# Modulated block: two gated feed-forwards around a state-space and gated-MLP mixer

A Trainium2 kernel in Tile, and a series of changes to it. Each change is traced through the code, then its result is given.

Most weights arrive through `raw` (seven slots of tag `raw`); most of these, but not the modulation weights, are cut into a high and a low float32r part, and `mm3` accumulates three products per operand pair in PSUM. Pools `gp`, `dp` and `mp` give tags `gu`, `dn` and `mi` four, two and two tiles of [P, 512] F32; the Trainium skill's page "PSUM — Partial Sum Buffer" gives a bank 2 KiB per partition and eight banks, so all eight are in use. The opening transposes the inputs, computes the row norms (`total`, `root`, `spread`) and the first modulation vectors (`first_mods`, `mod_take`), and then `run` walks `tasks`, fetching loads two tasks ahead and spending credit on the `side` queue. Most SBUF work tiles share the tag `slot` with 70 slots. Data dependencies, slot releases, the first-write order within each tag and the pins of instructions passed to `tc.keep_in_program_order` order the work.

## The inputs

The reference program's inputs, by name, type and shape:

~~~text
x: float32 [1, 256, 2048]
c: float32 [1, 2048]
ctx: float32 [1, 256, 2048]
c_ctx: float32 [2048]
w_mod: float32 [1, 2048, 18432]
b_mod: float32 [1, 18432]
norm_ffn1: float32 [1, 2048]
ffn1_w_gate: float32 [1, 2048, 5504]
ffn1_w_up: float32 [1, 2048, 5504]
ffn1_w_down: float32 [1, 5504, 2048]
norm_mix: float32 [1, 2048]
w_in: float32 [1, 2048, 4640]
conv_w: float32 [1, 5, 1536]
conv_b: float32 [1, 1536]
dt_bias: float32 [1, 2, 16]
a_log: float32 [1, 2, 16]
d_skip: float32 [1, 16]
ssd_norm_g: float32 [1, 1024]
gmlp_norm_g: float32 [1, 1024]
gmlp_norm_b: float32 [1, 1024]
gmlp_w_s: float32 [1, 8, 128, 128]
gmlp_b_s: float32 [1, 8, 128]
w_out: float32 [1, 2048, 2048]
norm_ffn2: float32 [1, 2048]
ffn2_w_gate: float32 [1, 2048, 5504]
ffn2_w_up: float32 [1, 2048, 5504]
ffn2_w_down: float32 [1, 5504, 2048]
norm_final: float32 [2048]
~~~

## The kernel

This version passes the check below. Parts that the changes do not touch are left out, as marked.

~~~python
from collections import deque
from contextlib import ExitStack
import concourse.bass as bass
import concourse.tile as tile
from concourse import mybir
from concourse.masks import make_identity
from concourse._compat import with_exitstack
F32 = mybir.dt.float32
F32R = mybir.dt.float32r
AF = mybir.ActivationFunctionType
ALU = mybir.AluOpType
PSUM = bass.MemoryType.PSUM
P = 128
D = 2048
KT = D // P
KP = KT // 2
DFF = 5504
FT = DFF // P
TX = 256
T = 512
A_DIM = 1024
SSD = 1024
NH = 16
EPS = 1e-6
# ... lines 25 to 27 left out
NSLOT = 70
EARLY = 10
@with_exitstack
def tile_block(ctx: ExitStack, tc: tile.TileContext, a, out: bass.AP):
    nc = tc.nc
    cp = ctx.enter_context(tc.tile_pool(name="cp", bufs=1))
    sp = ctx.enter_context(tc.tile_pool(name="sp", bufs=NSLOT))
    rp = ctx.enter_context(tc.tile_pool(name="rp", bufs=7))
    wp = ctx.enter_context(tc.tile_pool(name="wp", bufs=3))
    gp = ctx.enter_context(tc.tile_pool(name="gp", bufs=4, space=PSUM))
    dp = ctx.enter_context(tc.tile_pool(name="dp", bufs=2, space=PSUM))
    mp = ctx.enter_context(tc.tile_pool(name="mp", bufs=2, space=PSUM))
    count = [0]
    def uid(s):
        count[0] += 1
        return f"{s}_{count[0]}"
    def slot(shape, dt=F32, n="s"):
        return sp.tile(shape, dt, tag="slot", name=uid(n))
    def const(shape, n, dt=F32):
        return cp.tile(shape, dt, tag=n, name=n)
    def small(t, src):
        nc.gpsimd.dma_start(t, src)
    def raw(shape, src):
        t = rp.tile(shape, F32, tag="raw", name=uid("raw"))
        nc.sync.dma_start(t, src)
        return t
    def split(src, shape):
        hi = wp.tile(shape, F32R, tag="hi", name=uid("hi"))
        lo = wp.tile(shape, F32R, tag="lo", name=uid("lo"))
# ... lines 57 to 64 left out
    def loaded(shape, src):
        return lambda: split(raw(shape, src), shape)
    def loaded1(w, k0, nk, c0, n):
        def f():
            return parts_of(raw([P, nk, n], krows(w, k0, nk, c0, n)), nk, n)
        return f
# ... lines 71 to 78 left out
    def bank():
        return gp.tile([P, 512], F32, tag="gu", name=uid("gu"))
    def dbank():
        return dp.tile([P, 512], F32, tag="dn", name=uid("dn"))
    def mbank():
        return mp.tile([P, 512], F32, tag="mi", name=uid("mi"))
    def mm3(ps, w, x, first, last):
        wh, wl = w
        xh, xl = x
        nc.tensor.matmul(ps, lhsT=wh, rhs=xh, start=first, stop=False)
        nc.tensor.matmul(ps, lhsT=wh, rhs=xl, start=False, stop=False)
        nc.tensor.matmul(ps, lhsT=wl, rhs=xh, start=False, stop=last)
    def krows(w, k0, nk, c0, n):
        return w[k0 * P:(k0 + nk) * P, c0:c0 + n].rearrange("(k p) n -> p k n", p=P)
    tt = nc.vector.tensor_tensor
# ... lines 94 to 124 left out
    for q in range(4):
        for i in range(4):
            t = slot([P, 512], n="xin")
            src = (a["x"] if i < 2 else a["ctx"])[0]
            nc.sync.dma_start(t, src[(i % 2) * P:(i % 2 + 1) * P, q * 512:(q + 1) * 512])
            xin[i, q] = t
            if q and vectors and i % 2:
                nc.sync.dma_start(*vectors.pop(0))
    for dst, src in vectors:
        nc.sync.dma_start(dst, src)
    ident = const([P, P], "ident")
    make_identity(nc, ident)
# ... lines 137 to 147 left out
        return m
    LE = mask("LE", 1, -1, ALU.is_ge)
    LT = mask("LT", 1, -1, ALU.is_gt)
    GE = mask("GE", -1, 1, ALU.is_ge)
    GT = mask("GT", -1, 1, ALU.is_gt)
    tasks = []
    side = deque()
    credit = [0.0]
    def add(load, mm, steps=0, budget=0.0):
        tasks.append([load, mm, [], steps, budget])
    def then(f):
        tasks[-1][2].append(f)
    def work(budget):
        credit[0] = min(credit[0], 3.0) + budget
        while side and credit[0] > 0:
            cost, f = side.popleft()
            credit[0] -= cost
            f()
    def staged(items, lag=1):
        for t in range(len(items) + lag * (max(len(i) for i in items) - 1)):
            for j in range(len(items)):
                if j <= t and (t - j) % lag == 0 and (t - j) // lag < len(items[j]):
                    side.append(items[j][(t - j) // lag])
    def run():
        ready = deque()
        n = 0
        for t in range(len(tasks)):
            while n < len(tasks) and n <= t + 2:
                ready.append(tasks[n][0] and tasks[n][0]())
                n += 1
            load, mm, after, steps, budget = tasks[t]
            mm(ready.popleft())
            for f in after:
                f()
            step(steps)
            work(budget)
    XT = [slot([P, 2, TX], n="xt") for _ in range(KP)]
    XC = [slot([P, 2, TX], n="xc") for _ in range(KP)]
    def xpair(kp, v):
        return (XT if v == 0 else XC)[kp]
    def xcol(k, v):
        return xpair(k // 2, v)[:, k % 2, :]
    def rstd(r, src, n):
        ts(r, src, 1.0 / n, EPS, op0=ALU.mult, op1=ALU.add)
        act(r, r, AF.Sqrt)
        nc.vector.reciprocal(r, r)
    root_of_one = const([P, 1], "root_of_one")
    def root_table():
        tc.keep_in_program_order(act(root_of_one, ones[:, 0:1], AF.Sqrt))
    def rstd_rows(sums, nt):
        st = {}
        def total():
            ps = mbank()
            for j, pieces in enumerate(sums()):
                for i, x in enumerate(pieces):
                    nc.tensor.matmul(ps[:, j:j + 1], lhsT=x, rhs=ones[:, 0:1], start=(i == 0), stop=(i == len(pieces) - 1))
            st["ps"] = ps
        def root():
            r = slot([P, nt], n="r")
            rstd(r, st["ps"][:, 0:nt], D)
            dg = st["dg"] = slot([P, nt, P], n="dg")
            tt(dg, ident.unsqueeze(1).broadcast_to([P, nt, P]), r.unsqueeze(2).broadcast_to([P, nt, P]), op=ALU.mult)
        def spread():
            ps = mbank()
            nc.tensor.matmul(ps[:, 0:nt * P], lhsT=ones, rhs=st["dg"], start=True, stop=True)
            R = st["R"] = slot([P, nt * P], n="R")
            nc.scalar.copy(R, ps[:, 0:nt * P])
        return st, [(0.0, total), (1.0, root), (0.0, spread)]
    acc = []
    for kp in range(KP):
        for v in range(2):
            ps = bank()
            for k in range(2):
                for i in range(2):
                    kx = 2 * kp + k
                    nc.tensor.transpose(ps[:, k * TX + i * P:k * TX + (i + 1) * P],
                                        xin[2 * v + i, kx // 4][:, (kx % 4) * P:(kx % 4 + 1) * P], ident)
            x = xpair(kp, v)
            (nc.vector.tensor_copy if kp % 2 == 0 or v == 0 else nc.scalar.copy)(x, ps.rearrange("p (k t) -> p k t", k=2))
            sq = slot([P, 2, TX], n="sq")
            act(sq, x, AF.Square)
            if kp == 0:
                acc.append(sq)
            else:
                (ptt if v else tt)(acc[v], acc[v], sq, op=ALU.add)
    hh, hl = [], []
    def h_new():
# ... lines 235 to 239 left out
    def modulated(kp, vs, R, G, S, mul):
        st = {}
        a0, a1 = vs[0] * TX, (vs[-1] + 1) * TX
        def scale():
            for v in vs:
                st[v] = slot([P, 2, TX], n="xr")
                mul(st[v], xpair(kp, v), R(v).unsqueeze(1).broadcast_to([P, 2, TX]), op=ALU.mult)
        def affine():
            for i in range(2):
                k = 2 * kp + i
                t = st["t", i] = slot([P, a1 - a0], n="t")
                for v in vs:
                    act(t[:, v * TX - a0:(v + 1) * TX - a0], st[v][:, i, :], AF.Identity, scale=G(k, v), bias=S(k, v))
        def parts():
            for i in range(2):
                k = 2 * kp + i
                t, h = st["t", i], hh[k][:, a0:a1]
                nc.vector.tensor_copy(h, t)
                tt(hl[k][:, a0:a1], t, h.bitcast(F32), op=ALU.subtract)
        return [(0.0, scale), (0.1, affine), (1.06 * len(vs), parts)]
    vt = const([P, 272], "vt")
    def small_turn():
        vps = mbank()
        nc.tensor.transpose(vps[:, 0:n1], v1[0:n1, :], ident[0:n1, 0:n1])
        nc.tensor.transpose(vps[:, 128:204], v2[0:76, :], ident[0:76, 0:76])
        nc.tensor.transpose(vps[:, 256:384], v3, ident)
        nc.vector.tensor_copy(vt[:, 0:n1], vps[:, 0:n1])
        nc.vector.tensor_copy(vt[:, n1:n1 + 76], vps[:, 128:204])
        nc.vector.tensor_copy(vt[:, n1 + 76:], vps[:, 256:384])
    def vec(n, j, k=1):
        return vt[:, off[n] + j:off[n] + j + k]
    def convw(w, j):
        return vt[:, n1 + w * 12 + j:n1 + w * 12 + j + 1]
    def bmod(part, t, n):
        s = part * KT + t
        s = n1 + 76 + s if s < 128 else n1 + 60 + s - 128
        return vt[:, s:s + n]
    wmod = a["w_mod"][0].rearrange("(p j) n -> p j n", j=KT)
    MOD = [const([P, KT, 2 if p_ < 5 else 1], f"mod{p_}") for p_ in range(9)]
    def mod_load(part, tp, j0):
        n0 = part * D + tp * 256
        return wmod[:, j0:j0 + 4, n0:n0 + 256]
    def gemv(ps, w, j0, pin=None):
        for i in range(4):
            mm = nc.tensor.matmul(
                ps[32 * i:32 * i + 32, :], lhsT=sc[:, j0 + i, :], rhs=w(i),
                start=(j0 == 0), stop=(j0 == KT - 4),
            )
            if pin:
                pin(mm)
    def mod_take(ps, parts):
        st = {}
        def copy():
            st["m"] = slot([P, 512], n="m")
            nc.vector.tensor_copy(st["m"], ps)
        def turn():
            pt = mbank()
            for i in range(4):
                nc.tensor.transpose(pt[:, i * P:(i + 1) * P], st["m"][:, i * P:(i + 1) * P], ident)
            for i, (part, tp) in enumerate(parts):
                dst = MOD[part][:, 2 * tp:2 * tp + 2, :]
                nc.vector.tensor_reduce(
                    out=dst,
                    in_=pt[:, i * 256:(i + 1) * 256].rearrange("p (t g w) -> p t w g", g=4, w=32)[:, :, 0:2, :],
                    axis=mybir.AxisListType.X, op=ALU.add,
                )
                tt(dst, dst, bmod(part, 2 * tp, 2).unsqueeze(2).broadcast_to([P, 2, 2]), op=ALU.add)
        return copy, turn
    def scale_of(part, n, k0=0, k1=KT):
        m = MOD[part][:, k0:k1, :]
        stt(m, m, 1.0, vec(n, k0, k1 - k0).unsqueeze(2).broadcast_to([P, k1 - k0, m.shape[2]]),
            op0=ALU.add, op1=ALU.mult)
    def column(part):
        return lambda k, v: MOD[part][:, k, v:v + 1]
    def background():
        late = deque()
        for tp in range(0, KP, 2):
            ps = mbank()
            parts = ((2, tp), (2, tp + 1))
            for i in range(2):
                for j0 in range(0, KT, 4):
# ... lines 321 to 324 left out
                    yield
            copy, turn = mod_take(ps, parts)
            copy()
            late.append(turn)
        late.popleft()()
        ts(MOD[2], MOD[2], 0.5, None, op0=ALU.mult)
        def close(accs, dst, bias):
            st = {}
            def total():
                ps = mbank()
                for g in range(4):
                    nc.tensor.matmul(ps[32 * g:32 * g + 32, :], lhsT=ones[:, 0:32], rhs=accs[g], start=True, stop=True)
                st["m"] = slot([P, 512], n="m")
                nc.scalar.copy(st["m"], ps)
            def turn():
                pt = mbank()
                for i in range(4):
                    nc.tensor.transpose(pt[:, i * P:(i + 1) * P], st["m"][:, i * P:(i + 1) * P], ident)
                tt(dst, pt.rearrange("p (t g w) -> p g t w", g=4, w=32)[:, :, :, 0], bias, op=ALU.add)
            return total, turn
        for p_ in (3, 4, 6, 7, 5, 8):
            nv = 2 if p_ < 5 else 1
            for q0 in range(0, 4, 4 // nv):
                accs = []
                for q in range(q0, q0 + 4 // nv):
                    acc = [slot([P, 512], n="macc") for _ in range(nv)]
                    accs += acc
                    n0 = p_ * D + q * 512
                    for j0 in range(0, KT, 2):
                        w = raw([P, 2, 512], wmod[:, j0:j0 + 2, n0:n0 + 512])
                        for i in range(2):
                            for v in range(nv):
                                s = sc[:, j0 + i, v:v + 1]
                                if j0 + i == 0:
                                    ts(acc[v], w[:, 0, :], s, None, op0=ALU.mult)
                                else:
                                    stt(acc[v], w[:, i, :], s, acc[v], op0=ALU.mult, op1=ALU.add)
                        if late:
                            late.popleft()()
                        yield
                if nv == 1:
                    dst = MOD[p_][:, :, 0].rearrange("p (g t) -> p g t", g=4)
                    bias = bmod(p_, 0, KT).rearrange("p (g t) -> p g t", g=4)
                else:
                    dst = MOD[p_][:, 4 * q0:4 * q0 + 8, :].rearrange("p (c t) v -> p c v t", c=2)
                    bias = bmod(p_, 4 * q0, 8).rearrange("p (c t) -> p c t", c=2).unsqueeze(2).broadcast_to([P, 2, 2, 4])
                    dst, bias = dst, bias
                late.extend(close(accs, dst, bias))
        while late:
            late.popleft()()
        ts(MOD[8], MOD[8], 0.5, None, op0=ALU.mult)
        scale_of(4, "norm_mix")
        scale_of(7, "norm_ffn2")
    bg = background()
    def step(n=1):
        for _ in range(n):
            next(bg, None)
    wg, wu, wd = (a["ffn1_w_" + n][0] for n in ("gate", "up", "down"))
    h_new()
    N0 = 3
    def first_mods(kp):
        ps = mbank()
        def piece(i, part, j0):
            w = raw([P, 4, 256], mod_load(part, kp, j0))
            return lambda: gemv(ps[:, i * 256:(i + 1) * 256], lambda x: w[:, x, :], j0, tc.keep_in_program_order)
        pieces = [piece(i, part, j0) for i, part in enumerate((1, 0)) for j0 in range(0, KT, 4)]
        return pieces, mod_take(ps, ((1, kp), (0, kp)))
    def first_mods_now(kp):
        pieces, take = first_mods(kp)
        for f in pieces:
            f()
        return take
    take = first_mods_now(0)
    R0, pieces = rstd_rows(lambda: [[acc[j // 2][:, i, (j % 2) * P:(j % 2 + 1) * P] for i in range(2)] for j in range(4)], 4)
    def first_h(kp, take, copied=False):
        scale, affine, parts = modulated(
            kp, (0, 1), lambda v: R0["R"][:, v * TX:(v + 1) * TX], column(1), column(0), ptt)
        if not copied:
            take[0]()
        scale[1]()
        take[1]()
        scale_of(1, "norm_ffn1", 2 * kp, 2 * kp + 2)
        affine[1]()
        parts[1]()
    pieces[0][1]()
    small_turn()
    for cost, f in pieces[1:]:
        f()
    first_h(0, take)
    first_h(1, first_mods_now(1))
    g0 = []
    def first_cols(kp, n, w):
        def mm(hl_):
            hi, lo = hl_
            if not g0:
                g0.extend([bank() for _ in range(4)] + [dbank() for _ in range(2)])
            for i in range(2):
                k = 2 * kp + i
                for t in range(N0):
                    c = slice(t * P, (t + 1) * P)
                    mm3(g0[n * N0 + t], (hi[:, i, c], lo[:, i, c]), (hh[k], hl[k]), k == 0, k == KT - 1)
                    for f in between.get((kp, n, i * N0 + t), ()):
                        f()
        def before(hl_):
            if n == 0 and kp + 2 < KP:
                weave(kp)
            mm(hl_)
        add(loaded([P, 2, N0 * P], krows(w, 2 * kp, 2, 0, N0 * P)), before)
    between = {}
    def weave(kp):
        pieces, take = first_mods(kp + 2)
        for j, f in enumerate(pieces):
            at = [0, 1, 3, 4, 6, 7, 9, 10][j]
            between.setdefault((kp, at // 6, at % 6), []).append(f)
        between.setdefault((kp, 1, 5), []).append(take[0])
        between.setdefault((kp + 1, 0, 1), []).append(lambda: first_h(kp + 2, take, True))
    def gated(dst, g, u):
        s = slot([P, T], n="sg")
        act(s, g, AF.Silu)
        tt(s, s, u, op=ALU.mult)
        h = slot([P, T], F32R, n="ah")
        l = slot([P, T], F32R, n="al")
        nc.scalar.copy(h, s)
        tt(l, s, h.bitcast(F32), op=ALU.subtract)
        dst.append((h, l))
    for kp in range(KP):
        for n, w in enumerate((wg, wu)):
            first_cols(kp, n, w)
    def pair(m, dst, steps):
        ps = {}
        def unit(n, w, k0):
            def mm(hl_):
                hi, lo = hl_
                if k0 == 0:
                    ps[n] = [bank(), bank()]
                for i in range(4):
                    k = k0 + i
                    for t in range(2):
                        c = slice(t * P, (t + 1) * P)
                        mm3(ps[n][t], (hi[:, i, c], lo[:, i, c]), (hh[k], hl[k]), k == 0, k == KT - 1)
            add(loaded([P, 4, 256], krows(w, k0, 4, m * P, 256)), mm, steps)
        for n, w in enumerate((wg, wu)):
            for k0 in range(0, KT, 4):
                unit(n, w, k0)
        for t in range(2):
            then(lambda t=t: gated(dst, ps[0][t], ps[1][t]))
    def down(m0, n, act_t, vs, after=lambda dg: None, steps=1, budget=0.0):
        a0, a1 = vs[0] * TX, (vs[-1] + 1) * TX
        def fold(d, ps):
            for v in vs:
                x = xcol(d, v)
                stt(x, ps[:, v * TX:(v + 1) * TX], MOD[2][:, d, v:v + 1], x, op0=ALU.mult, op1=ALU.add)
        def unit(dg, st, f0, fn):
            def mm(hl_):
                hi, lo = hl_
                if f0 == 0:
                    st.extend([(dbank if dg % 2 else bank)() for _ in range(2)])
                for dd in range(2):
                    c = slice(dd * P, (dd + 1) * P)
                    for i in range(fn):
                        f = f0 + i
                        h, l = act_t[f]
                        mm3(st[dd][:, a0:a1], (hi[:, i, c], lo[:, i, c]), (h[:, a0:a1], l[:, a0:a1]), f == 0, f == n - 1)
# ... lines 488 to 504 left out
        def chain():
            R, pieces = rstd_rows(lambda: [[st["acc"][:, i, j * P:(j + 1) * P] for i in range(2)] for j in range(2)], 2)
            side.extend(pieces)
            staged([modulated(kp, (v,), lambda _: R["R"], column(4), column(3), ptt) for kp in range(KP)])
# ... lines 509 to 532 left out
    win = a["w_in"][0]
    def tok_block(w, r0, c0, n, lh, ll, ks, pss, new, budget=2.0, lag=0):
        late = deque()
        nk = len(ks)
        def mms(idx, hi, lo, c):
            cs = slice(c * P, (c + 1) * P)
            k = ks[idx]
            mm3(pss[c][:, 0:n], (lh(k)[:, cs], ll(k)[:, cs]), (hi, lo), idx == 0, idx == nk - 1)
        def flush(cnt):
            while late and cnt:
                mms(*late.popleft())
                cnt -= 1
        def unit(u, un):
            def mm(hl_):
                if u == 0:
                    pss.extend([new() for _ in range(2)])
                if not lag:
                    hi, lo = hl_
                    hl_ = [(hi[:, i, :], lo[:, i, :]) for i in range(un)]
                for i in range(un):
                    mms(u + i, *hl_[i], 0)
                    late.append((u + i, *hl_[i], 1))
                    if len(late) > lag:
                        flush(1)
# ... lines 557 to 561 left out
    KS = list(range(KT))
    hk = (lambda k: hh[k]), (lambda k: hl[k])
    def proj(c0, func, n, dst):
        pss = []
        tok_block(win, 0, c0, 512, hk[0], hk[1], KS, pss, bank)
        def take(c):
            t = slot([P, 512], n=n)
            act(t, pss[c], func)
            dst.append(t)
# ... lines 571 to 577 left out
        def mm(hl_):
            hi, lo = hl_
            if k == 0:
                pbc.extend([bank()[:, 0:w] for w in (T, T, TX, TX)] + [dbank()[0:32, :]])
            for t, (ps, w) in enumerate(zip(pbc, (T, T, TX, TX, T))):
                c = slice(t * P, t * P + ps.shape[0])
                mm3(ps, (hi[:, c], lo[:, c]), (hh[k][:, 0:w], hl[k][:, 0:w]), k == 0, k == KT - 1)
# ... lines 585 to 588 left out
    DT = const([P, 4, 32], "DT")
    AA = const([P, 4, 32], "AA")
    EX = const([P, 4, 96], "EX")
    DTE = const([P, 4, 32], "DTE")
    def dt_chain():
        st = {}
        def take():
            st["dts"] = slot([32, T], n="dts")
            nc.vector.tensor_copy(st["dts"], pbc[4])
            act(alog_bc, alog_bc, AF.Exp)
        def turn():
            pt = mbank()
            for i in range(4):
                nc.tensor.transpose(pt[:, i * 32:(i + 1) * 32], st["dts"][:, i * P:(i + 1) * P], ident[0:32, 0:32])
            xb = st["xb"] = slot([P, 4, 32], n="xb")
            tt(xb, pt[:, 0:P].rearrange("p (i h) -> p i h", h=32), bias_bc.unsqueeze(1).broadcast_to([P, 4, 32]), op=ALU.add)
            ee = st["ee"] = slot([P, 4, 32], n="ee")
            act(ee, xb, AF.Abs)
            act(ee, ee, AF.Exp, scale=-1.0)
        def plus():
            xb, ee = st["xb"], st["ee"]
            uu = slot([P, 4, 32], n="uu")
            ts(uu, ee, 1.0, None, op0=ALU.add)
            act(DT, uu, AF.Ln)
            cr = slot([P, 4, 32], n="cr")
            ts(cr, uu, -1.0, None, op0=ALU.add)
            tt(cr, ee, cr, op=ALU.subtract)
            nc.vector.reciprocal(uu, uu)
            tt(cr, cr, uu, op=ALU.mult)
            ts(xb, xb, 0.0, None, op0=ALU.max)
            tt(cr, cr, xb, op=ALU.add)
            tt(DT, DT, cr, op=ALU.add)
            stt(AA, DT, -1.0, alog_bc.unsqueeze(1).broadcast_to([P, 4, 32]), op0=ALU.mult, op1=ALU.mult)
        def sums():
            pe = mbank().rearrange("p (i c) -> p i c", i=4)
            af, ab = AA[:, :, 0:16], AA[:, :, 16:32]
            for o, w, m_, r_ in ((0, 16, GT, af), (16, 16, LT, ab), (64, 16, LE, af), (80, 16, GE, ab), (32, 32, ones, AA)):
                nc.tensor.matmul(pe[:, :, o:o + w], lhsT=m_, rhs=r_, start=True, stop=True)
            act(EX, pe[:, :, 0:96], AF.Exp)
            tt(DTE, DT, EX[:, :, 0:32], op=ALU.mult)
        return [(0.6, take), (0.4, turn), (2.4, plus), (0.2, sums)]
    def hb(v, n=8, w=64):
        return v.unsqueeze(2).broadcast_to([P, n, w])
    def dec(s, c, d, g):
        o = 32 + d * 16 + g * 8
        return hb(EX[:, s * 2 + c, o:o + 8])
# ... lines 635 to 640 left out
    BT = slot([P, 2, TX], n="BT")
    CT = slot([P, 2, TX], n="CT")
    def conv(j, pss, n):
        ns = 1 if j >= 10 else 2
        x, y = slot([P, ns, TX], n="cx"), slot([P, ns, TX], n="cy")
        def take():
            nc.scalar.copy(x, pss[n].rearrange("p (s t) -> p s t", s=ns))
            act(y, x, AF.Identity, scale=convw(2, j), bias=vec("conv_b", j))
        def taps():
            for q in (0, 1, 3, 4):
                o = q - 2
                d0, d1 = max(0, -o), TX - max(0, o)
                stt(y[:, :, d0:d1], x[:, :, d0 + o:d1 + o], convw(q, j), y[:, :, d0:d1], op0=ALU.mult, op1=ALU.add)
            if j >= 10:
                act(CT[:, j - 10, :], y[:, 0, :], AF.Silu)
                return
            if j >= 8:
                act(BT[:, j - 8, :], y[:, 0, :], AF.Silu)
            act(y, y, AF.Silu)
        def turn():
            pt = mbank()
            for i in range(4):
                nc.tensor.transpose(pt[:, i * P:(i + 1) * P], y[:, i // 2, (i % 2) * P:(i % 2 + 1) * P], ident)
            for i in range(4):
                s, c = i // 2, i % 2
                if j >= 8:
                    dst = btm[s][:, c, (j - 8) * P:(j - 7) * P]
                else:
                    dst = xtm[s, c, j // 4][:, (j % 4) * P:(j % 4 + 1) * P]
                (nc.vector.tensor_copy if i % 2 else nc.scalar.copy)(dst, pt[:, i * P:(i + 1) * P])
        return [(0.0, take), (2.4 if ns == 2 else 1.3, taps)] + ([(0.5, turn)] if j < 10 else [])
    def bc_side():
        c = [conv(8 + i, pbc, i) for i in range(4)]
        d = dt_chain()
        staged([c[2], c[3], c[0], c[1], d])
    then(bc_side)
    def x_block(j0, budget):
        pss = []
        def unit(k0):
            def mm(hl_):
                hi, lo = hl_
                if k0 == 0:
                    pss.extend([bank() for _ in range(4)])
                for i in range(2):
                    k = k0 + i
                    for t in range(4):
                        c = slice(t * P, (t + 1) * P)
                        mm3(pss[t], (hi[:, i, c], lo[:, i, c]), (hh[k], hl[k]), k == 0, k == KT - 1)
            add(loaded([P, 2, 512], krows(win, k0, 2, O2 + j0 * P, 512)), mm, 0, budget)
        for k0 in range(0, KT, 2):
            unit(k0)
        then(lambda: staged([conv(j0 + i, pss, i) for i in range(4)]))
    def h3(t):
        return t.rearrange("p (h e) -> p h e", h=8)
    prev = {}
    def states(d, g):
        c1, c2 = (0, 1) if d == 0 else (1, 0)
        xw, ps = {}, {}
        def weigh(s, c):
            def f():
                xw[s, c] = slot([P, 512], n="xw")
                ptt(h3(xw[s, c]), h3(xtm[s, c, g]),
                    hb(DTE[:, s * 2 + c, d * 16 + g * 8:d * 16 + g * 8 + 8]), op=ALU.mult)
            return f
        def mm(s, c):
            ps[s, c] = dbank()
            nc.tensor.matmul(ps[s, c], lhsT=btm[s][:, c, g * P:(g + 1) * P], rhs=xw[s, c], start=True, stop=True)
        def s1():
            mm(1, c1)
            h = prev[c1, d, g] = slot([P, 512], n="h")
            tt(h3(h), h3(ps[1, c1]), dec(1, c2, d, g), op=ALU.mult)
# ... lines 712 to 722 left out
    def cbs():
        cb = mbank().rearrange("p (i q) -> p i q", i=4)
        for c in range(2):
            for g in range(2):
                cs = slice(c * P, (c + 1) * P)
                nc.tensor.matmul(cb[:, c * 2 + g, :], lhsT=BT[:, g, cs], rhs=CT[:, g, cs], start=True, stop=True)
        for n, m_ in (("U", LE), ("L", GE)):
            cbt[n] = slot([P, 4, P], n="cb")
# ... lines 731 to 733 left out
    def heads(c, g):
        st = {}
        def ramps(hq):
            def f():
                h0 = g * 8 + hq * 4
                rf, rb = slot([P, 4, P], n="rf"), slot([P, 4, P], n="rb")
                tt(rf, LE.unsqueeze(1).broadcast_to([P, 4, P]), hb(AA[:, c, h0:h0 + 4], 4, P), op=ALU.mult)
                ptt(rb, GE.unsqueeze(1).broadcast_to([P, 4, P]), hb(AA[:, c, 16 + h0:20 + h0], 4, P), op=ALU.mult)
                st["r", hq] = rf, rb
            return f
        def decays(hq):
            def f():
                h0 = g * 8 + hq * 4
                rf, rb = st["r", hq]
                sg = mbank()
                nc.tensor.matmul(sg, lhsT=GT, rhs=rf, start=True, stop=False)
                nc.tensor.matmul(sg, lhsT=LT, rhs=rb, start=False, stop=True)
                es, w3 = slot([P, 4, P], n="es"), slot([P, 4, P], n="w3")
                act(es, sg.rearrange("p (h q) -> p h q", h=4), AF.Exp)
                for h in range(4):
                    ts(w3[:, h, :], cbt["U"][:, c * 2 + g, :], DT[:, c, h0 + h:h0 + h + 1], None, op0=ALU.mult)
                    stt(w3[:, h, :], cbt["L"][:, c * 2 + g, :], DT[:, c, 16 + h0 + h:17 + h0 + h], w3[:, h, :],
                        op0=ALU.mult, op1=ALU.add)
                st["w", hq] = es, w3
            return f
        def diag(hq):
            def f():
                es, w3 = st["w", hq]
                tt(w3, w3, es, op=ALU.mult)
                if hq == 0:
                    st["y"] = dbank()
                for h in range(4):
                    e = (hq * 4 + h) * 64
                    nc.tensor.matmul(st["y"][:, e:e + 64], lhsT=w3[:, h, :], rhs=xtm[0, c, g][:, e:e + 64],
                                     start=True, stop=True)
            return f
        def skip():
            y = ys[c, g] = slot([P, 512], n="y")
            ptt(h3(y), h3(xtm[0, c, g]), hb(dsk[:, g * 8:g * 8 + 8]), op=ALU.mult)
        def add():
            tt(ys[c, g], ys[c, g], st["y"], op=ALU.add)
        def off(d):
            def f():
                y = ys[c, g]
                cs = slice(c * P, (c + 1) * P)
                po = mbank()
                nc.tensor.matmul(po, lhsT=CT[:, g, cs], rhs=prev[c, d, g], start=True, stop=True)
                t2 = slot([P, 512], n="t2")
                o = 64 + d * 16 + g * 8
                tt(h3(t2), h3(po), hb(EX[:, c, o:o + 8]), op=ALU.mult)
                ptt(y, y, t2, op=ALU.add)
# ... lines 785 to 791 left out
        def norm2():
            rstd(st["ss"], st["ss"], 512)
            stt(ys[c, g], ys[c, g], st["ss"], sgb[g], op0=ALU.mult, op1=ALU.mult)
        return [[(0.6, ramps(0)), (1.4, decays(0)), (0.7, diag(0))],
                [(0.6, ramps(1)), (1.4, decays(1)), (0.7, diag(1)), (0.6, add)],
                [(0.1, skip), (0.1, lambda: None), (0.7, off(0)), (0.7, off(1))]], [(0.1, norm), (0.8, norm2)]
    def to_feat(key, srcs):
        items = []
        for i in range(0, 4, 2):
            def f(i=i):
                pt = mbank()
                for k in range(2):
                    for c in range(2):
                        nc.tensor.transpose(pt[:, k * TX + c * P:k * TX + (c + 1) * P],
                                            srcs()[c][:, (i + k) * P:(i + k + 1) * P], ident)
                p3 = pt.rearrange("p (k t) -> p k t", k=2)
                h = slot([P, 2, TX], F32R, n="mixh")
                l = slot([P, 2, TX], F32R, n="mixl")
                nc.scalar.copy(h, p3)
                tt(l, p3, h.bitcast(F32), op=ALU.subtract)
                mix[key * 2 + i // 2] = h, l
            items.append((0.7, f))
        return items
    def group_gain(g):
        sgb.append(slot([P, 512], n="sgbc"))
        small(sgb[g], a["ssd_norm_g"][:, g * 512:(g + 1) * 512].partition_broadcast(P))
    def ssd(g):
        side.append((0.0, lambda: group_gain(g)))
        staged([i for d in range(2) for i in states(d, g)])
        n0, n1_ = heads(0, g), heads(1, g)
        staged(n0[0] + n1_[0])
        staged([n0[1], n1_[1]])
    def ssd_out(g):
        side.extend(to_feat(2 + g, lambda: [ys[0, g], ys[1, g]]))
    v_ = {0: [], 1: []}
    u_ = {0: [], 1: []}
    wsT = []
    def gate_weights(q):
        st = {}
        def load():
            st["w"] = slot([P, 4, P], n="wsr")
            small(st["w"], a["gmlp_w_s"][0, q * 4:q * 4 + 4].rearrange("h q k -> q h k"))
        def turn():
            pt = mbank()
            for i in range(4):
                nc.tensor.transpose(pt[:, i * P:(i + 1) * P], st["w"][:, i, :], ident)
            wsT.append(slot([P, 4, P], n="wsT"))
            nc.scalar.copy(wsT[q], pt.rearrange("p (i q) -> p i q", i=4))
        return [(1.0, load), (0.0, turn)]
    def v_norm(c):
        mv, rs = slot([P, 2], n="mv"), slot([P, 1], n="rs")
        def stats():
            st = slot([P, 2, 6], n="st")
            for q in range(2):
                nc.vector.bn_stats(st[:, q, :], v_[q][c])
            nc.vector.bn_aggr(mv, st.rearrange("p a b -> p (a b)"))
            rstd(rs, mv[:, 1:2], 1)
        def centre():
            for q in range(2):
                ts(v_[q][c], v_[q][c], mv[:, 0:1], rs, op0=ALU.subtract, op1=ALU.mult)
# ... lines 852 to 858 left out
        def f():
            for n, op in (("gmlp_norm_g", ALU.mult), ("gmlp_norm_b", ALU.add)):
                for c in range(2):
                    ptt(v_[q][c], v_[q][c], ws[n], op=op)
        return [(0.5, load), (0.3, f)]
    def gate_heads(q, c):
        st = {}
        def mm():
            st["ps"] = mbank()
            for i in range(4):
                nc.tensor.matmul(st["ps"][:, i * P:(i + 1) * P], lhsT=wsT[q][:, i, :],
                                 rhs=v_[q][c][:, i * P:(i + 1) * P], start=True, stop=True)
        def gate():
            for i in range(4):
# ... lines 873 to 875 left out
    def gmlp_side():
        staged([v_norm(c) for c in range(2)])
        staged([gate_weights(q) for q in range(2)])
        staged([v_affine(q) for q in range(2)])
    def u_side(q):
        staged([gate_heads(q, c) for c in range(2)])
        side.extend(to_feat(q, lambda: u_[q]))
# ... lines 883 to 896 left out
    Y = {}
    def residual(q, i):
        def f():
            pt = mbank()
            for k in range(4):
                nc.tensor.transpose(pt[:, k * P:(k + 1) * P], xcol(q * 4 + k, 0)[:, i * P:(i + 1) * P], ident)
            Y[i, q] = slot([P, 512], n="Y")
            nc.scalar.copy(Y[i, q], pt)
# ... lines 905 to 914 left out
    def rows(part, q):
        side.append((0.1, lambda: gate_row(part, q)))
    def residuals():
        for q in range(4):
            rows(5, q)
            side.extend([(0.1, residual(q, i)) for i in range(2)])
# ... lines 921 to 931 left out
    def ffn2_norm(i):
        st = {}
        cs = slice(i * P, (i + 1) * P)
        def start():
# ... lines 936 to 939 left out
            for q in range(4):
                st[q] = slot([P, 512], n="xr")
                ts(st[q], Y[i, q], sr, None, op0=ALU.mult)
        def turn(q):
            pt = mbank()
            for k in range(4):
                nc.tensor.transpose(pt[:, k * P:(k + 1) * P], st[q][:, k * P:(k + 1) * P], ident)
            t = st["t", q] = slot([P, 4, P], n="t")
            for k in range(4):
                kx = q * 4 + k
                act(t[:, k, :], pt[:, k * P:(k + 1) * P], AF.Identity, scale=MOD[7][:, kx, :], bias=MOD[6][:, kx, :])
# ... lines 951 to 958 left out
    def mixed_out(pss, q, i):
        t = slot([P, 512], n="t5")
        tt(t, pss[i], grows[5, q], op=ALU.mult)
        tt(Y[i, q], Y[i, q], t, op=ALU.add)
        jk = slot([P, 512], n="jk")
        act(jk, Y[i, q], AF.Square, accum_out=ssq[i][:, q:q + 1])
# ... lines 965 to 973 left out
    F = {}
# ... lines 975 to 987 left out
    def gate_up(pu, srcs, n):
        for c in range(2):
            s = srcs[c][:, 0:n]
            tt(s, s, pu[c][:, 0:n], op=ALU.mult)
    def transposed(srcs, n):
        for t0 in range(0, n // P, 2):
            tn = min(2, n // P - t0)
            pt = mbank()
            for k in range(tn):
                for c in range(2):
# ... lines 998 to 1005 left out
    def accumulate(pss, q, first):
        for i in range(2):
            if first:
                F[i, q] = slot([P, 512], n="F")
                nc.scalar.copy(F[i, q], pss[i])
            else:
                tt(F[i, q], F[i, q], pss[i], op=ALU.add)
    def down2(m0, n):
        for q in range(4):
            pss = []
            tok_block(wd, m0, q * 512, 512, lambda k: acts[m0 + k][0], lambda k: acts[m0 + k][1],
                      list(range(n)), pss, dbank if q % 2 else bank)
            then(lambda pss=pss, q=q: accumulate(pss, q, m0 == 0))
            if m0 == 32:
                then(lambda q=q: prepare(q))
    wr, wg0, pg0 = [], [], []
    def fetch(u):
        wr.append(raw([P, 2, 512], krows(wg, 2 * u, 2, 0, 512)))
    def cut(u):
        wg0.extend(parts_of(wr[u], 2, 512))
    def gate0(c, k0, k1):
        for k in range(k0, k1):
            if k == 0:
                pg0.append(bank())
            h, l = (x(k)[:, c * P:(c + 1) * P] for x in h2p)
            mm3(pg0[c], (h, l), wg0[k], k == 0, k == KT - 1)
    def start2(i):
        mixed_out(pss, 3, i)
        N2[i][0]()
    def turn2(i, q):
        N2[i][1](q)
    def parts2(i, q):
        N2[i][2](q)
    t0 = len(tasks) - 8
    for u in range(6):
        tasks[t0 + 2 + u][2].append(lambda u=u: fetch(u))
    then(lambda: work(1000))
    add(None, lambda _: [f(*x) for f, *x in ((pinned.__setitem__, 0, 2), (cut, 0), (root_table,), (start2, 0), (cut, 1), (cut, 2), (flush, 7), (turn2, 0, 0), (flush, 3), (parts2, 0, 0), (turn2, 0, 1), (flush, 2), (turn2, 0, 2), (parts2, 0, 1), (flush, 4), (start2, 1), (turn2, 0, 3), (parts2, 0, 2), (cut, 3), (parts2, 0, 3), (fetch, 6),)])
    add(None, lambda _: [f(*x) for f, *x in ((gate0, 0, 0, 4), (cut, 4), (gate0, 0, 4, 6), (fetch, 7), (turn2, 1, 0), (gate0, 0, 6, 8), (cut, 5), (turn2, 1, 1), (parts2, 1, 0), (gate0, 0, 8, 10), (turn2, 1, 2), (parts2, 1, 1), (gate0, 0, 10, 12), (cut, 6), (turn2, 1, 3), (parts2, 1, 2), (gate0, 0, 12, 14), (cut, 7), (parts2, 1, 3), (gate0, 0, 14, 16),)])
    add(None, lambda _: [f(*x) for f, *x in ((gate0, 1, 0, 6),)])
    add(None, lambda _: [f(*x) for f, *x in ((gate0, 1, 6, 11),)])
    add(None, lambda _: [f(*x) for f, *x in ((gate0, 1, 11, 16),)])
    srcs = None
    done = 0
    for b, n in enumerate(blocks):
        pg, pu = [], []
        if b == 0:
            pg = pg0
        else:
            tok_block(wg, 0, b * 512, n, *h2p, KS, pg, bank)
            tasks[len(tasks) - 5][2].append(lambda srcs=srcs, n=blocks[b - 1]: transposed(srcs, n))
        srcs = []
        then(lambda pg=pg, srcs=srcs, n=n: silu(pg, srcs, n))
        if b == 1:
            then(gain_rows)
        if b % 2 == 0 and 0 < b < 10:
            down2(done, 8)
            done += 8
        tok_block(wu, 0, b * 512, n, *h2p, KS, pu, bank)
        then(lambda pu=pu, srcs=srcs, n=n: gate_up(pu, srcs, n))
    then(root_table)
    down2(done, 8)
    tasks[len(tasks) - 14][2].append(lambda: transposed(srcs, 384))
# ... lines 1069 to 1071 left out
    def prepare(q):
        for i in range(2):
            ptt(F[i, q], F[i, q], grows[8, q], op=ALU.mult)
            ptt(Y[i, q], Y[i, q], F[i, q], op=ALU.add)
    def last_mm(q, i, k):
        cs = slice(i * P, (i + 1) * P)
        if k == 0:
            psl[q, i] = (dbank if q % 2 else bank)()
        h, l = acts[done + k]
        mm3(psl[q, i], (h[:, cs], l[:, cs]), ws[q, k], k == 0, k == 2)
# ... lines 1082 to 1101 left out
    def early(us):
        for q, k0, nk, load in us:
            for x, p in enumerate(load()):
                ws[q, k0 + x] = p
    for x in range(8):
        tasks[len(tasks) - EARLY + x][2].append(lambda x=x: early(units[x:x + 1]))
    for q in range(4):
        for k0, nk in ((0, 2), (2, 1)):
            def mm(_, q=q, k0=k0, nk=nk):
                for x in range(nk):
                    last_mm(q, 0, k0 + x)
# ... lines 1113 to 1121 left out
_INS = [
# ... lines 1123 to 1127 left out
def kernel(**inputs):
# ... lines 1129 to 1135 left out
    for name in _INS:
        v = _np.ascontiguousarray(inputs[name])
        arrays[f"in_{name}_dram"] = v
        args[name] = nc.dram_tensor(f"in_{name}_dram", v.shape, _mybir.dt.from_np(v.dtype), kind="ExternalInput").ap()
    out = nc.dram_tensor("out_0_dram", (1, TX, D), F32, kind="ExternalOutput").ap()
# ... lines 1141 to 1145 left out
~~~

## The check

Each version is built for the chip and then run in the instruction-level simulator with its race detector on. The run must end, and the outputs must be finite and agree with the reference within bounds. A version can fail by a data race (a PSUM bank conflict among them), a semaphore race, a deadlock, NaN or inf, wrong values, a read of memory that it has not written, or a refusal by the build. The simulator fills memory that was never written with NaN and refuses most reads of bytes that still belong to an earlier tile. Tile gives a tile its slot at its first write; tiles of one tag take their slots in the order in which the code first writes them, while other ready work may be reordered; a deadlock over slots is found when the kernel is built.

## Change 1, to the kernel above

~~~diff
--- before.py
+++ after.py
@@ -194,10 +194,10 @@
     root_of_one = const([P, 1], "root_of_one")
     def root_table():
         tc.keep_in_program_order(act(root_of_one, ones[:, 0:1], AF.Sqrt))
-    def rstd_rows(sums, nt):
+    def rstd_rows(sums, nt, new=mbank):
         st = {}
         def total():
-            ps = mbank()
+            ps = new()
             for j, pieces in enumerate(sums()):
                 for i, x in enumerate(pieces):
                     nc.tensor.matmul(ps[:, j:j + 1], lhsT=x, rhs=ones[:, 0:1], start=(i == 0), stop=(i == len(pieces) - 1))
@@ -208,7 +208,7 @@
             dg = st["dg"] = slot([P, nt, P], n="dg")
             tt(dg, ident.unsqueeze(1).broadcast_to([P, nt, P]), r.unsqueeze(2).broadcast_to([P, nt, P]), op=ALU.mult)
         def spread():
-            ps = mbank()
+            ps = new()
             nc.tensor.matmul(ps[:, 0:nt * P], lhsT=ones, rhs=st["dg"], start=True, stop=True)
             R = st["R"] = slot([P, nt * P], n="R")
             nc.scalar.copy(R, ps[:, 0:nt * P])
@@ -389,13 +389,8 @@
             return lambda: gemv(ps[:, i * 256:(i + 1) * 256], lambda x: w[:, x, :], j0, tc.keep_in_program_order)
         pieces = [piece(i, part, j0) for i, part in enumerate((1, 0)) for j0 in range(0, KT, 4)]
         return pieces, mod_take(ps, ((1, kp), (0, kp)))
-    def first_mods_now(kp):
-        pieces, take = first_mods(kp)
-        for f in pieces:
-            f()
-        return take
-    take = first_mods_now(0)
-    R0, pieces = rstd_rows(lambda: [[acc[j // 2][:, i, (j % 2) * P:(j % 2 + 1) * P] for i in range(2)] for j in range(4)], 4)
+    mods = [first_mods(kp) for kp in range(2)]
+    R0, pieces = rstd_rows(lambda: [[acc[j // 2][:, i, (j % 2) * P:(j % 2 + 1) * P] for i in range(2)] for j in range(4)], 4, dbank)
     def first_h(kp, take, copied=False):
         scale, affine, parts = modulated(
             kp, (0, 1), lambda v: R0["R"][:, v * TX:(v + 1) * TX], column(1), column(0), ptt)
@@ -406,12 +401,9 @@
         scale_of(1, "norm_ffn1", 2 * kp, 2 * kp + 2)
         affine[1]()
         parts[1]()
-    pieces[0][1]()
-    small_turn()
-    for cost, f in pieces[1:]:
+    (total, root, spread), (m0, take0), (m1, take1) = [f for _, f in pieces], *mods
+    for f in (*m0[:5], total, *m0[5:], small_turn, root, *m1[:1], spread, *m1[1:2], lambda: first_h(0, take0), *m1[2:], take1[0]):
         f()
-    first_h(0, take)
-    first_h(1, first_mods_now(1))
     g0 = []
     def first_cols(kp, n, w):
         def mm(hl_):
@@ -430,7 +422,7 @@
                 weave(kp)
             mm(hl_)
         add(loaded([P, 2, N0 * P], krows(w, 2 * kp, 2, 0, N0 * P)), before)
-    between = {}
+    between = {(0, 0, 1): [lambda: first_h(1, take1, True)]}
     def weave(kp):
         pieces, take = first_mods(kp + 2)
         for j, f in enumerate(pieces):
~~~

The change interleaves the first two modulation passes with `total`, `small_turn`, `root` and `spread`, moves the `rstd_rows` banks of `R0` to `dbank`, and defers `first_h(1)` into `between`. Two things are to be checked: whether the second `first_mods` bank can obtain an `mi` slot before `take0[0]` frees the first, and whether the sixteen `raw` loads issued up front can cycle through seven slots.

The first writes of tag `mi` come in this order: `m0[0]`, `small_turn`, `m1[0]`, then `pt` in `take0`'s turn. `mp` has two slots. The first bank keeps one until `take0[0]`. `vps` takes the other, and its only readers are three `tensor_copy` calls into `vt`, a tile of `cp`, so it is released without the first bank. `m1[0]` takes that slot. `total` and `spread` write two `dn` banks, so `R` is written before `take0[0]` writes its `m` in tag `slot`, and that copy then frees a slot for `pt`.

`first_mods(0)` and `first_mods(1)` issue eight loads each, sixteen against `bufs=7`. Load n + 7 reuses load n, which the four matmuls of one `gemv` release. Load 8 waits for `m0[0]`, load 15 for `m0[7]`, load 16 for `m1[0]`. The pieces run in load order, so none waits for a later load.

`first_h(1, take1, True)` at `(0, 0, 1)` writes `hh[2]` and `hh[3]` ahead of their readers at `kp` 1.

Verdict: it passes the check.

Result: the version passed the check.

## Change 2, to the kernel above

~~~diff
--- before.py
+++ after.py
@@ -291,7 +291,7 @@
         st = {}
         def copy():
             st["m"] = slot([P, 512], n="m")
-            nc.vector.tensor_copy(st["m"], ps)
+            tc.keep_in_program_order(nc.vector.tensor_copy(st["m"], ps))
         def turn():
             pt = mbank()
             for i in range(4):
@@ -368,7 +368,6 @@
                 else:
                     dst = MOD[p_][:, 4 * q0:4 * q0 + 8, :].rearrange("p (c t) v -> p c v t", c=2)
                     bias = bmod(p_, 4 * q0, 8).rearrange("p (c t) -> p c t", c=2).unsqueeze(2).broadcast_to([P, 2, 2, 4])
-                    dst, bias = dst, bias
                 late.extend(close(accs, dst, bias))
         while late:
             late.popleft()()
~~~

The change keeps the copy of `ps` into `st["m"]` inside `mod_take` in program order and deletes an assignment of `dst` and `bias` to themselves. Two things are to be checked: whether every `mi` tile first written before that copy can get a slot without waiting for it, and whether `bias` and `dst` reach `close` with the same values and shapes.

Before `take[0]()` in `first_h(0, take)`, four `mi` tiles are first written: `ps` of `first_mods(0)`, of `total`, `vps`, and `ps` of `spread`. The first keeps one of two slots. `total`'s bank is read by the first `ts` of `rstd`, called in `root`; it stands before the copy and depends on `total` alone, so it can run ahead of `small_turn` and hand over the second slot. Three `tensor_copy` calls into `vt` release `vps`, and the scalar copy into `R` releases `spread`'s bank. None of these reads waits for the pinned copy, and `R` precedes `m` in tag `slot`. In `weave`, `ps` holds one slot from `(kp, 0, 0)` to `(kp, 1, 5)`; the `pt` of `first_h(kp + 1)` uses the other and its own turn reads it. `background` calls `copy()` after eight yields, and there too the pin makes the copy wait for instructions earlier in the code, not for later ones.

`dst, bias = dst, bias` rebinds two names to themselves. In the `else` branch both stay [P, 2, 2, 4], sixteen values per partition. `late.extend(close(accs, dst, bias))` stays outside both branches, so `nv == 1` reaches it too, and the arguments are bound at the call.

Verdict: it passes the check.

Result: the version passed the check.

## Change 3, on top of change 1

~~~diff
--- before.py
+++ after.py
@@ -194,10 +194,10 @@
     root_of_one = const([P, 1], "root_of_one")
     def root_table():
         tc.keep_in_program_order(act(root_of_one, ones[:, 0:1], AF.Sqrt))
-    def rstd_rows(sums, nt, new=mbank):
+    def rstd_rows(sums, nt):
         st = {}
         def total():
-            ps = new()
+            ps = mbank()
             for j, pieces in enumerate(sums()):
                 for i, x in enumerate(pieces):
                     nc.tensor.matmul(ps[:, j:j + 1], lhsT=x, rhs=ones[:, 0:1], start=(i == 0), stop=(i == len(pieces) - 1))
@@ -208,7 +208,7 @@
             dg = st["dg"] = slot([P, nt, P], n="dg")
             tt(dg, ident.unsqueeze(1).broadcast_to([P, nt, P]), r.unsqueeze(2).broadcast_to([P, nt, P]), op=ALU.mult)
         def spread():
-            ps = new()
+            ps = mbank()
             nc.tensor.matmul(ps[:, 0:nt * P], lhsT=ones, rhs=st["dg"], start=True, stop=True)
             R = st["R"] = slot([P, nt * P], n="R")
             nc.scalar.copy(R, ps[:, 0:nt * P])
@@ -390,7 +390,7 @@
         pieces = [piece(i, part, j0) for i, part in enumerate((1, 0)) for j0 in range(0, KT, 4)]
         return pieces, mod_take(ps, ((1, kp), (0, kp)))
     mods = [first_mods(kp) for kp in range(2)]
-    R0, pieces = rstd_rows(lambda: [[acc[j // 2][:, i, (j % 2) * P:(j % 2 + 1) * P] for i in range(2)] for j in range(4)], 4, dbank)
+    R0, pieces = rstd_rows(lambda: [[acc[j // 2][:, i, (j % 2) * P:(j % 2 + 1) * P] for i in range(2)] for j in range(4)], 4)
     def first_h(kp, take, copied=False):
         scale, affine, parts = modulated(
             kp, (0, 1), lambda v: R0["R"][:, v * TX:(v + 1) * TX], column(1), column(0), ptt)
~~~

The change removes the `new` parameter of `rstd_rows`, so that `total` and `spread` take their banks from `mbank` instead of `dbank`. Two things are to be checked: whether `vps` in `small_turn` can obtain an `mi` slot while the banks of `first_mods(0)` and `total` are held, and whether `spread` can obtain one with both `first_mods` banks written and `take0[0]` later in the code.

`m0[:5]` gives the first `first_mods` bank one `mi` slot and `total` takes the second. `vps` is third. The only reader of `total`'s bank is the first `ts` of `rstd` in `root`, which needs no `mi` slot and is not pinned, so it can run ahead of `small_turn` and free the slot. `vps` gets it, and three `tensor_copy` calls into `vt` give it back.

`m1[:1]` is next in the tag and takes that slot. Now both `mi` slots hold `first_mods` banks, and the matmul of `spread` asks for a third. The first bank is released when `take0[0]` copies it into `st["m"]`. That tile has tag `slot`, and its first write follows that of `R` in the code. `R` is first written by `nc.scalar.copy(R, ps[:, 0:nt * P])`, which reads the very bank `spread` lacks.

The second bank is released by `take1[0]`, which needs seven more `m1` pieces, pinned behind `spread`, and whose `m` also follows `R`. Two slots, two holders, and each release waits for `spread`: the circle is closed.

Verdict: it deadlocks.

Result: the version deadlocked.

~~~text
DeadlockException: Deadlock detected!
Tile mi_122_439 (needed by I-440, InstMatmult from kernel.py::212) is waiting for a slot of tag 'mi' of pool 'mp' (bufs=2); all of that tag's slots are held by mi_100_347, mi_109_364.
Tile raw_143_517 (needed by I-518, InstDMACopy from kernel.py::52) is waiting for a slot of tag 'raw' of pool 'rp' (bufs=7); all of that tag's slots are held by raw_111_367, raw_112_369, raw_113_371, raw_114_373, raw_115_375, raw_116_377, raw_117_379.
If the tiles on a line above must be live at the same time, raise bufs= for their tag or give some of them another tag.
  line 1133, in kernel: with _tile.TileContext(nc) as tc:
~~~

## Change 4, on top of change 1

~~~diff
--- before.py
+++ after.py
@@ -163,6 +163,8 @@
             cost, f = side.popleft()
             credit[0] -= cost
             f()
+    def idle():
+        pass
     def staged(items, lag=1):
         for t in range(len(items) + lag * (max(len(i) for i in items) - 1)):
             for j in range(len(items)):
@@ -208,7 +210,7 @@
             dg = st["dg"] = slot([P, nt, P], n="dg")
             tt(dg, ident.unsqueeze(1).broadcast_to([P, nt, P]), r.unsqueeze(2).broadcast_to([P, nt, P]), op=ALU.mult)
         def spread():
-            ps = new()
+            ps = mbank()
             nc.tensor.matmul(ps[:, 0:nt * P], lhsT=ones, rhs=st["dg"], start=True, stop=True)
             R = st["R"] = slot([P, nt * P], n="R")
             nc.scalar.copy(R, ps[:, 0:nt * P])
@@ -259,7 +261,7 @@
         return [(0.0, scale), (0.1, affine), (1.06 * len(vs), parts)]
     vt = const([P, 272], "vt")
     def small_turn():
-        vps = mbank()
+        vps = bank()
         nc.tensor.transpose(vps[:, 0:n1], v1[0:n1, :], ident[0:n1, 0:n1])
         nc.tensor.transpose(vps[:, 128:204], v2[0:76, :], ident[0:76, 0:76])
         nc.tensor.transpose(vps[:, 256:384], v3, ident)
@@ -291,7 +293,7 @@
         st = {}
         def copy():
             st["m"] = slot([P, 512], n="m")
-            nc.vector.tensor_copy(st["m"], ps)
+            tc.keep_in_program_order(nc.vector.tensor_copy(st["m"], ps))
         def turn():
             pt = mbank()
             for i in range(4):
@@ -402,7 +404,7 @@
         affine[1]()
         parts[1]()
     (total, root, spread), (m0, take0), (m1, take1) = [f for _, f in pieces], *mods
-    for f in (*m0[:5], total, *m0[5:], small_turn, root, *m1[:1], spread, *m1[1:2], lambda: first_h(0, take0), *m1[2:], take1[0]):
+    for f in (*m0, total, small_turn, root, *m1[:3], spread, lambda: first_h(0, take0), *m1[3:], take1[0]):
         f()
     g0 = []
     def first_cols(kp, n, w):
@@ -660,7 +662,7 @@
                 else:
                     dst = xtm[s, c, j // 4][:, (j % 4) * P:(j % 4 + 1) * P]
                 (nc.vector.tensor_copy if i % 2 else nc.scalar.copy)(dst, pt[:, i * P:(i + 1) * P])
-        return [(0.0, take), (2.4 if ns == 2 else 1.3, taps)] + ([(0.5, turn)] if j < 10 else [])
+        return [(0.0, take), (2.0 if ns == 2 else 1.1, taps)] + ([(0.5, turn)] if j < 10 else [])
     def bc_side():
         c = [conv(8 + i, pbc, i) for i in range(4)]
         d = dt_chain()
@@ -673,9 +675,8 @@
                 hi, lo = hl_
                 if k0 == 0:
                     pss.extend([bank() for _ in range(4)])
-                for i in range(2):
-                    k = k0 + i
-                    for t in range(4):
+                for t, i in ((t, i) for t in (2, 3, 0, 1) for i in range(2)):
+                        k = k0 + i
                         c = slice(t * P, (t + 1) * P)
                         mm3(pss[t], (hi[:, i, c], lo[:, i, c]), (hh[k], hl[k]), k == 0, k == KT - 1)
             add(loaded([P, 2, 512], krows(win, k0, 2, O2 + j0 * P, 512)), mm, 0, budget)
@@ -814,6 +815,7 @@
         staged(n0[0] + n1_[0])
         staged([n0[1], n1_[1]])
     def ssd_out(g):
+        side.append((3.0, idle))
         side.extend(to_feat(2 + g, lambda: [ys[0, g], ys[1, g]]))
     v_ = {0: [], 1: []}
     u_ = {0: [], 1: []}
~~~

The change moves `spread` to `mbank` and `small_turn` to `bank`, pins the `mod_take` copy, reorders the opening and the `x_block` matmuls, and changes the side-work costs. Two things are to be checked: whether `spread` can obtain an `mi` slot when the pinned copy freeing one follows it, and whether each `pss[t]` obtains a `gu` slot and accumulates from `start` to `stop` in the new order.

`total` still uses `new`, here `dbank`, and `vps` is a `gu` tile, so neither takes an `mi` slot. The first writes of `mi` are `m0[0]`, then `m1[0]` from `*m1[:3]`, then `spread`'s `ps`. `mp` has two slots, and the two `first_mods` banks fill them. The first is read by the copy in `take0[0]`, called from `first_h(0, take0)` after `spread`; it is pinned there, and its `st["m"]` follows `R` in tag `slot`. `R` is written from `spread`'s bank. The second is read by `take1[0]`, which needs the five pinned pieces `*m1[3:]` after `spread`. So `spread` waits for a slot, each slot waits for a copy, and each copy waits for `spread`.

In `x_block` there are four `pss` tiles for four `gu` slots, and a tile gets its slot at its first write, so the order 2, 3, 0, 1 is legal. For each `t`, `k` still rises from 0, with `start`, to 15, with `stop`: 48 matmuls into one bank. That place is sound, but the build ends in a deadlock at `spread`.

Verdict: it deadlocks.

Result: the version deadlocked.

~~~text
DeadlockException: Deadlock detected!
Tile mi_122_447 (needed by I-448, InstMatmult from kernel.py::214) is waiting for a slot of tag 'mi' of pool 'mp' (bufs=2); all of that tag's slots are held by mi_100_347, mi_109_364.
Tile raw_155_540 (needed by I-541, InstDMACopy from kernel.py::52) is waiting for a slot of tag 'raw' of pool 'rp' (bufs=7); all of that tag's slots are held by raw_113_371, raw_114_373, raw_115_375, raw_116_377, raw_117_379, raw_153_536, raw_154_538.
If the tiles on a line above must be live at the same time, raise bufs= for their tag or give some of them another tag.
  line 1135, in kernel: with _tile.TileContext(nc) as tc:
~~~

## Change 5, on top of change 1

~~~diff
--- before.py
+++ after.py
@@ -157,12 +157,16 @@
         tasks.append([load, mm, [], steps, budget])
     def then(f):
         tasks[-1][2].append(f)
+    def play(*steps):
+        add(None, lambda _: [f(*args) for f, *args in steps])
     def work(budget):
         credit[0] = min(credit[0], 3.0) + budget
         while side and credit[0] > 0:
             cost, f = side.popleft()
             credit[0] -= cost
             f()
+    def idle():
+        pass
     def staged(items, lag=1):
         for t in range(len(items) + lag * (max(len(i) for i in items) - 1)):
             for j in range(len(items)):
@@ -208,7 +212,7 @@
             dg = st["dg"] = slot([P, nt, P], n="dg")
             tt(dg, ident.unsqueeze(1).broadcast_to([P, nt, P]), r.unsqueeze(2).broadcast_to([P, nt, P]), op=ALU.mult)
         def spread():
-            ps = new()
+            ps = mbank()
             nc.tensor.matmul(ps[:, 0:nt * P], lhsT=ones, rhs=st["dg"], start=True, stop=True)
             R = st["R"] = slot([P, nt * P], n="R")
             nc.scalar.copy(R, ps[:, 0:nt * P])
@@ -291,7 +295,7 @@
         st = {}
         def copy():
             st["m"] = slot([P, 512], n="m")
-            nc.vector.tensor_copy(st["m"], ps)
+            tc.keep_in_program_order(nc.vector.tensor_copy(st["m"], ps))
         def turn():
             pt = mbank()
             for i in range(4):
@@ -368,7 +372,6 @@
                 else:
                     dst = MOD[p_][:, 4 * q0:4 * q0 + 8, :].rearrange("p (c t) v -> p c v t", c=2)
                     bias = bmod(p_, 4 * q0, 8).rearrange("p (c t) -> p c t", c=2).unsqueeze(2).broadcast_to([P, 2, 2, 4])
-                    dst, bias = dst, bias
                 late.extend(close(accs, dst, bias))
         while late:
             late.popleft()()
@@ -402,7 +405,7 @@
         affine[1]()
         parts[1]()
     (total, root, spread), (m0, take0), (m1, take1) = [f for _, f in pieces], *mods
-    for f in (*m0[:5], total, *m0[5:], small_turn, root, *m1[:1], spread, *m1[1:2], lambda: first_h(0, take0), *m1[2:], take1[0]):
+    for f in (*m0, total, small_turn, root, *m1[:3], spread, lambda: first_h(0, take0), *m1[3:], take1[0]):
         f()
     g0 = []
     def first_cols(kp, n, w):
@@ -426,7 +429,7 @@
     def weave(kp):
         pieces, take = first_mods(kp + 2)
         for j, f in enumerate(pieces):
-            at = [0, 1, 3, 4, 6, 7, 9, 10][j]
+            at = (j * 3 + 1) // 2 - j % 2
             between.setdefault((kp, at // 6, at % 6), []).append(f)
         between.setdefault((kp, 1, 5), []).append(take[0])
         between.setdefault((kp + 1, 0, 1), []).append(lambda: first_h(kp + 2, take, True))
@@ -660,7 +663,7 @@
                 else:
                     dst = xtm[s, c, j // 4][:, (j % 4) * P:(j % 4 + 1) * P]
                 (nc.vector.tensor_copy if i % 2 else nc.scalar.copy)(dst, pt[:, i * P:(i + 1) * P])
-        return [(0.0, take), (2.4 if ns == 2 else 1.3, taps)] + ([(0.5, turn)] if j < 10 else [])
+        return [(0.0, take), (2.0 if ns == 2 else 1.1, taps)] + ([(0.5, turn)] if j < 10 else [])
     def bc_side():
         c = [conv(8 + i, pbc, i) for i in range(4)]
         d = dt_chain()
@@ -673,9 +676,8 @@
                 hi, lo = hl_
                 if k0 == 0:
                     pss.extend([bank() for _ in range(4)])
-                for i in range(2):
-                    k = k0 + i
-                    for t in range(4):
+                for t, i in ((t, i) for t in (2, 3, 0, 1) for i in range(2)):
+                        k = k0 + i
                         c = slice(t * P, (t + 1) * P)
                         mm3(pss[t], (hi[:, i, c], lo[:, i, c]), (hh[k], hl[k]), k == 0, k == KT - 1)
             add(loaded([P, 2, 512], krows(win, k0, 2, O2 + j0 * P, 512)), mm, 0, budget)
@@ -814,6 +816,7 @@
         staged(n0[0] + n1_[0])
         staged([n0[1], n1_[1]])
     def ssd_out(g):
+        side.append((3.0, idle))
         side.extend(to_feat(2 + g, lambda: [ys[0, g], ys[1, g]]))
     v_ = {0: [], 1: []}
     u_ = {0: [], 1: []}
@@ -1024,6 +1027,8 @@
     def start2(i):
         mixed_out(pss, 3, i)
         N2[i][0]()
+    def pin_splits(n):
+        pinned[0] = n
     def turn2(i, q):
         N2[i][1](q)
     def parts2(i, q):
@@ -1032,11 +1037,15 @@
     for u in range(6):
         tasks[t0 + 2 + u][2].append(lambda u=u: fetch(u))
     then(lambda: work(1000))
-    add(None, lambda _: [f(*x) for f, *x in ((pinned.__setitem__, 0, 2), (cut, 0), (root_table,), (start2, 0), (cut, 1), (cut, 2), (flush, 7), (turn2, 0, 0), (flush, 3), (parts2, 0, 0), (turn2, 0, 1), (flush, 2), (turn2, 0, 2), (parts2, 0, 1), (flush, 4), (start2, 1), (turn2, 0, 3), (parts2, 0, 2), (cut, 3), (parts2, 0, 3), (fetch, 6),)])
-    add(None, lambda _: [f(*x) for f, *x in ((gate0, 0, 0, 4), (cut, 4), (gate0, 0, 4, 6), (fetch, 7), (turn2, 1, 0), (gate0, 0, 6, 8), (cut, 5), (turn2, 1, 1), (parts2, 1, 0), (gate0, 0, 8, 10), (turn2, 1, 2), (parts2, 1, 1), (gate0, 0, 10, 12), (cut, 6), (turn2, 1, 3), (parts2, 1, 2), (gate0, 0, 12, 14), (cut, 7), (parts2, 1, 3), (gate0, 0, 14, 16),)])
-    add(None, lambda _: [f(*x) for f, *x in ((gate0, 1, 0, 6),)])
-    add(None, lambda _: [f(*x) for f, *x in ((gate0, 1, 6, 11),)])
-    add(None, lambda _: [f(*x) for f, *x in ((gate0, 1, 11, 16),)])
+    play((pin_splits, 2), (cut, 0), (root_table,), (start2, 0), (cut, 1), (cut, 2), (flush, 7), (turn2, 0, 0),
+         (flush, 3), (parts2, 0, 0), (turn2, 0, 1), (flush, 2), (turn2, 0, 2), (parts2, 0, 1), (flush, 4),
+         (start2, 1), (turn2, 0, 3), (parts2, 0, 2), (cut, 3), (parts2, 0, 3), (fetch, 6))
+    play((gate0, 0, 0, 4), (cut, 4), (gate0, 0, 4, 6), (fetch, 7), (turn2, 1, 0), (gate0, 0, 6, 8), (cut, 5),
+         (turn2, 1, 1), (parts2, 1, 0), (gate0, 0, 8, 10), (turn2, 1, 2), (parts2, 1, 1), (gate0, 0, 10, 12),
+         (cut, 6), (turn2, 1, 3), (parts2, 1, 2), (gate0, 0, 12, 14), (cut, 7), (parts2, 1, 3), (gate0, 0, 14, 16))
+    play((gate0, 1, 0, 6))
+    play((gate0, 1, 6, 11))
+    play((gate0, 1, 11, 16))
     srcs = None
     done = 0
     for b, n in enumerate(blocks):
~~~

The change moves `spread` to `mbank`, pins the `mod_take` copy, reorders the opening and `x_block`, adjusts side-work costs, and rewrites `at` and the task lists through `play`. Two things are to be checked: whether `vps`, the second `first_mods` bank and `spread` all obtain `mi` slots given the pinned copy, and whether `to_feat` fills `mix` before its readers with `idle` queued ahead.

`mi` is first written by `m0[0]`, `vps`, `m1[0]` and then `spread`; `total` stays on `dbank`. The first bank holds one of two slots. `vps` takes the other and returns it after three `tensor_copy` calls into `vt`, none of them tied to the pinned copy. `m1[0]` takes it next. `spread`'s matmul then needs a third slot. The first bank is released by `take0[0]`, which comes after `spread` in the code and writes `st["m"]`, a tile of tag `slot` whose first write follows that of `R`. `R` is copied from `spread`'s bank. The second bank is released by `take1[0]`, behind `*m1[3:]`, five pieces pinned after `spread`. Both holders wait for `spread`, and `spread` waits for either of them.

`idle` writes no tile; it spends 3.0 of credit, and `popleft` keeps the `to_feat` entries in their order behind it. Each entry stores its `mix` pair in the call that writes both tiles; the readers stand in lines left out. The new `at` formula yields 0, 1, 3, 4, 6, 7, 9, 10, the old list, and `play` keeps the task steps. What remains is the deadlock at `spread`.

Verdict: it deadlocks.

Result: the version deadlocked.

~~~text
DeadlockException: Deadlock detected!
Tile mi_122_447 (needed by I-448, InstMatmult from kernel.py::216) is waiting for a slot of tag 'mi' of pool 'mp' (bufs=2); all of that tag's slots are held by mi_100_347, mi_109_364.
Tile raw_155_540 (needed by I-541, InstDMACopy from kernel.py::52) is waiting for a slot of tag 'raw' of pool 'rp' (bufs=7); all of that tag's slots are held by raw_113_371, raw_114_373, raw_115_375, raw_116_377, raw_117_379, raw_153_536, raw_154_538.
If the tiles on a line above must be live at the same time, raise bufs= for their tag or give some of them another tag.
  line 1142, in kernel: with _tile.TileContext(nc) as tc:
~~~
